# A change to a kernel

A Trainium2 kernel in Tile for eight cores. Each change is traced through the code before it is run; then its result is given, and at the end why.

## The reference

~~~python
import math
import jax, jax.numpy as jnp
from jax import lax
import numpy as np
D_MODEL = 1024
BATCH = 1
SEQ = 512
DEPTH = 1
HEAD_DIM = 64
SWA_HEADS = 8
SWA_KV_HEADS = 2
SWA_GROUP = SWA_HEADS // SWA_KV_HEADS
WINDOW = 128
DIFF_HEADS = 4
DIFF_VDIM = 2 * HEAD_DIM
BLOCK = 128
D_FF = 2816
CONV_WIDTH = 3
RMS_EPS = 1e-6
NEG_INF = -1e30
SWA_Q = SWA_HEADS * HEAD_DIM
SWA_KV = SWA_KV_HEADS * HEAD_DIM
DIFF_QK = DIFF_HEADS * 2 * HEAD_DIM
DIFF_V = DIFF_HEADS * DIFF_VDIM
IN_COLS = SWA_Q + 2 * SWA_KV + 2 * DIFF_QK + DIFF_V + 2 * D_MODEL
kernel_name = "hybrid_swa_sink_diffattn_alibi_convffn_adaln"
def _rmsnorm(x, g):
    xf = x.astype(jnp.float32)
    y = xf * lax.rsqrt(jnp.mean(xf * xf, axis=-1, keepdims=True) + RMS_EPS)
    return (y * g.astype(jnp.float32)).astype(x.dtype)
def _alibi_slopes(n):
    return jnp.array([2.0 ** (-8.0 * (i + 1) / n) for i in range(n)], dtype=jnp.float32)
def _sliding_window_attention(q, k, v, sinks, slopes):
    b, s, _, d = q.shape
    nb = s // BLOCK
    qb = q.reshape(b, nb, BLOCK, SWA_KV_HEADS, SWA_GROUP, d)
    def with_prev(t):
        tb = t.reshape(b, nb, BLOCK, SWA_KV_HEADS, d)
        prev = jnp.concatenate([jnp.zeros_like(tb[:, :1]), tb[:, :-1]], axis=1)
        return jnp.concatenate([prev, tb], axis=2)
    kb, vb = with_prev(k), with_prev(v)
    scores = jnp.einsum('bnqkgd,bnskd->bnkgqs', qb, kb).astype(jnp.float32) * (d ** -0.5)
    qi = jnp.arange(BLOCK)[:, None]
    kj = jnp.arange(2 * BLOCK)[None, :]
    delta = qi + BLOCK - kj
    key_pos = jnp.arange(nb)[:, None, None] * BLOCK - BLOCK + kj[None]
    valid = (delta >= 0) & (delta < WINDOW) & (key_pos >= 0)
    bias = -slopes[:, :, None, None] * delta.astype(jnp.float32)
    scores = jnp.where(valid[None, :, None, None], scores + bias, NEG_INF)
    sink = jnp.broadcast_to(sinks.astype(jnp.float32).reshape(SWA_KV_HEADS, SWA_GROUP, 1, 1),
                            scores.shape[:-1] + (1,))
    probs = jax.nn.softmax(jnp.concatenate([scores, sink], axis=-1), axis=-1)[..., :-1]
    out = jnp.einsum('bnkgqs,bnskd->bnqkgd', probs.astype(v.dtype), vb)
    return out.reshape(b, s, SWA_HEADS * d)
def _diff_attention(q, k, v, lam, lam_init, subln_g, slopes):
    b, s = q.shape[:2]
    nb = s // BLOCK
    qb = jnp.moveaxis(q.reshape(b, nb, BLOCK, DIFF_HEADS, 2, HEAD_DIM), 1, 0)
    key_pos = jnp.arange(s)
    scale = HEAD_DIM ** -0.5
    def block_fn(args):
        qblk, n = args
        scores = jnp.einsum('bqhmd,bshmd->bhmqs', qblk, k).astype(jnp.float32) * scale
        q_pos = n * BLOCK + jnp.arange(BLOCK)
        delta = q_pos[:, None] - key_pos[None, :]
        scores = scores - slopes[:, None, None, None] * delta.astype(jnp.float32)
        scores = jnp.where(delta >= 0, scores, NEG_INF)
        p = jax.nn.softmax(scores, axis=-1)
        a = p[:, :, 0] - lam * p[:, :, 1]
        return jnp.einsum('bhqs,bshe->bqhe', a.astype(v.dtype), v)
    out = lax.map(block_fn, (qb, jnp.arange(nb)))
    out = jnp.moveaxis(out, 0, 1).reshape(b, s, DIFF_HEADS, DIFF_VDIM)
    out = _rmsnorm(out, subln_g) * (1.0 - lam_init)
    return out.reshape(b, s, DIFF_V)
def _conv_ffn(h, w_up, conv_w, conv_b, w_down):
    u = h @ w_up
    a, g = jnp.split(u, 2, axis=-1)
    s = a.shape[1]
    ap = jnp.pad(a, ((0, 0), (CONV_WIDTH - 1, 0), (0, 0)))
    a = ap[:, 0:s] * conv_w[0] + ap[:, 1:s + 1] * conv_w[1] + ap[:, 2:s + 2] * conv_w[2] + conv_b
    return (jax.nn.gelu(a, approximate=False) * g) @ w_down
def setup_float32(seed: int = 0) -> dict:
    key = jax.random.key(0)
    ks = jax.random.split(key, 20)
    nrm = lambda k, shape, s: jax.random.normal(k, shape, jnp.float32) * s
    D = D_MODEL
    return {
        "x": nrm(ks[0], (BATCH, SEQ, D), 1.0),
        "c": nrm(ks[1], (BATCH, D), 1.0),
        "w_ada": nrm(ks[2], (DEPTH, D, 6 * D), 0.5 * D ** -0.5),
        "b_ada": nrm(ks[3], (DEPTH, 6 * D), 0.02),
        "norm1_g": 1.0 + nrm(ks[4], (DEPTH, D), 0.02),
        "w_in": nrm(ks[5], (DEPTH, D, IN_COLS), D ** -0.5),
        "swa_sinks": nrm(ks[6], (DEPTH, SWA_HEADS), 1.0),
        "diff_lambda": nrm(ks[7], (DEPTH, 4, HEAD_DIM), 0.1),
        "diff_subln_g": 1.0 + nrm(ks[8], (DEPTH, DIFF_VDIM), 0.02),
        "w_branch_swa": nrm(ks[9], (DEPTH, SWA_Q, D), SWA_Q ** -0.5),
        "w_branch_diff": nrm(ks[10], (DEPTH, DIFF_V, D), DIFF_V ** -0.5),
        "w_out": nrm(ks[11], (DEPTH, D, D), D ** -0.5),
        "norm2_g": 1.0 + nrm(ks[12], (DEPTH, D), 0.02),
        "w_up": nrm(ks[13], (DEPTH, D, 2 * D_FF), D ** -0.5),
        "conv_w": nrm(ks[14], (DEPTH, CONV_WIDTH, D_FF), CONV_WIDTH ** -0.5),
        "conv_b": nrm(ks[15], (DEPTH, D_FF), 0.02),
        "w_down": nrm(ks[16], (DEPTH, D_FF, D), D_FF ** -0.5),
        "final_g": 1.0 + nrm(ks[17], (D,), 0.02),
    }
def reference_float32(x, c, w_ada, b_ada, norm1_g, w_in, swa_sinks, diff_lambda, diff_subln_g,
              w_branch_swa, w_branch_diff, w_out, norm2_g, w_up, conv_w, conv_b, w_down, final_g):
    b, s, _ = x.shape
    sizes = [SWA_Q, SWA_KV, SWA_KV, DIFF_QK, DIFF_QK, DIFF_V, D_MODEL, D_MODEL]
    points = [int(p) for p in np.cumsum(sizes)[:-1]]
    slopes_swa = _alibi_slopes(SWA_HEADS).reshape(SWA_KV_HEADS, SWA_GROUP)
    slopes_diff = _alibi_slopes(DIFF_HEADS)
    cs = jax.nn.silu(c)
    for l in range(DEPTH):
        mod = cs @ w_ada[l] + b_ada[l]
        shift1, scale1, gate1, shift2, scale2, gate2 = [m[:, None, :] for m in jnp.split(mod, 6, axis=-1)]
        h = _rmsnorm(x, norm1_g[l]) * (1.0 + scale1) + shift1
        proj = h @ w_in[l]
        qa, ka, va, qd, kd, vd, ga, gd = jnp.split(proj, points, axis=-1)
        out_a = _sliding_window_attention(
            qa.reshape(b, s, SWA_HEADS, HEAD_DIM),
            ka.reshape(b, s, SWA_KV_HEADS, HEAD_DIM),
            va.reshape(b, s, SWA_KV_HEADS, HEAD_DIM),
            swa_sinks[l], slopes_swa)
        lam_init = 0.8 - 0.6 * math.exp(-0.3 * l)
        lp = diff_lambda[l].astype(jnp.float32)
        lam = jnp.exp(jnp.sum(lp[0] * lp[1])) - jnp.exp(jnp.sum(lp[2] * lp[3])) + lam_init
        out_d = _diff_attention(
            qd.reshape(b, s, DIFF_HEADS, 2, HEAD_DIM),
            kd.reshape(b, s, DIFF_HEADS, 2, HEAD_DIM),
            vd.reshape(b, s, DIFF_HEADS, DIFF_VDIM),
            lam, lam_init, diff_subln_g[l], slopes_diff)
        merged = (jax.nn.sigmoid(ga) * (out_a @ w_branch_swa[l])
                  + jax.nn.sigmoid(gd) * (out_d @ w_branch_diff[l]))
        x = x + gate1 * (merged @ w_out[l])
        h2 = _rmsnorm(x, norm2_g[l]) * (1.0 + scale2) + shift2
        x = x + gate2 * _conv_ffn(h2, w_up[l], conv_w[l], conv_b[l], w_down[l])
    return _rmsnorm(x, final_g)
_drawn_inputs = setup_float32
def setup_float32(seed=0):
    import zlib
    import numpy as np
    out = dict(_drawn_inputs(seed))
    spreads = {}
    factors = {'norm1_g': 8.0,
     'swa_sinks': 100.505,
     'diff_lambda': 3.973,
     'diff_subln_g': 27.309,
     'norm2_g': 8.0,
     'conv_b': 22.233,
     'final_g': 24.826}
    for name, (base, spread) in spreads.items():
        noise = np.random.default_rng([zlib.crc32(name.encode()), seed]).standard_normal(out[name].shape)
        drawn = base * np.exp(spread * noise) if base else spread * noise
        out[name] = __import__('jax').numpy.asarray(drawn.astype(out[name].dtype))
    for name, factor in factors.items():
        out[name] = (out[name] * factor).astype(out[name].dtype)
    return out
def setup_inputs():
    return {k: jnp.asarray(v).astype(jnp.bfloat16) for k, v in setup_float32(0).items()}
def reference(**inputs):
    out = reference_float32(**{k: v.astype(jnp.float32) for k, v in inputs.items()})
    return jax.tree.map(lambda v: v.astype(jnp.bfloat16), out)
~~~

## The kernel

This version passes the check below. Parts that the changes do not touch are left out, as marked.

~~~python
import ml_dtypes
import numpy as np
from concourse import mybir, bass
import concourse.tile as tile
BF = mybir.dt.bfloat16
F16 = mybir.dt.float16
F32 = mybir.dt.float32
ALU = mybir.AluOpType
ACTF = mybir.ActivationFunctionType
GROUPS = [list(range(8))]
EPS = 1e-6
ALL8 = ("core_a", "core_b", "hbm")
def input_shard_spec():
    return {
        "c": (None, ALL8),
        "w_ada": (None, ALL8, None),
        "norm2_g": (None, ALL8),
        "final_g": (ALL8,),
        "swa_sinks": (None, ("core_b", "hbm")),
        "w_branch_swa": (None, None, ALL8),
        "w_branch_diff": (None, None, ALL8),
        "w_out": (None, None, ALL8),
        "w_down": (None, None, ALL8),
    }
# ... lines 25 to 37 left out
def kernel(tc, ins, outs):
# ... lines 39 to 61 left out
    ):
        T = lambda shape, dt, name: sb.tile(shape, dt, name=name)
# ... lines 64 to 70 left out
        g_modc = T([128, 8, 8], F32, "g_modc")
# ... lines 72 to 76 left out
        xs = [T([128, 1024], BF, f"x{b}") for b in range(4)]
        wada1 = T([128, 2048], BF, "wada1")
        wada2 = T([128, 4096], BF, "wada2")
# ... lines 80 to 91 left out
        wdn = T([128, 8, 3, 128], BF, "wdn")
# ... lines 93 to 95 left out
        fgb = T([128, 128], BF, "fgb")
        idf = T([128, 128], F32, "idf")
        order, queued = [], []
        def after(inst, dep, cls):
            tc.add_manual_dep(
                inst.ins, dep.ins.name, mybir.DependencyInfo(cls, mybir.DependencyReason.DATA), reason="dma pacing")
        def D(o, i, small=False, depth=3):
            inst = nc.sync.dma_start(o, i)
            if order:
                after(inst, order[-1], mybir.DependencyClass.NoSync)
            order.append(inst)
            if not small:
                if len(queued) >= depth:
                    after(inst, queued[-depth], mybir.DependencyClass.Sync)
                queued.append(inst)
            return inst
        DA = nc.scalar.dma_start
        nc.vector.memset(rows[:], 0.0)
        nc.vector.memset(wdn[:, 7, :, :], 0.0)
        ncol = T([128, 4], F32, "ncol")
# ... lines 116 to 125 left out
        def load_rest():
# ... lines 127 to 140 left out
            for g in range(2):
                D(wg[:, :, g, :], w_in_v[:, :, bass.ds(pid * 128 + 2304 + 1024 * g, 128)])
            D(wada2[:, 0:3072], w_ada[:, 2048:5120])
            D(wba[:], ins["w_branch_swa"][0].rearrange("(k p) c -> p k c", p=128))
            D(wbd[:], ins["w_branch_diff"][0].rearrange("(k p) c -> p k c", p=128))
            D(wo[:], ins["w_out"][0].rearrange("(k p) c -> p k c", p=128))
            uoff = nc.s_assert_within(nc.sync.snap(pid * 384 - (pid >> 2) * ((pid >> 1) & 1) * (pid & 1) * 256), 0, 2432)
            D(rowsb[0:3, :], ins["conv_w"][0][:, bass.ds(uoff, 384)], True)
            D(rowsb[3:4, :], ins["conv_b"][:, bass.ds(uoff, 384)], True)
            wupv = w_up.rearrange("p k (g c) -> p k g c", g=2)
            for g in range(2):
                for k in (0, 4):
                    D(wup[:, k:k + 4, g, :], wupv[:, k:k + 4, g, bass.ds(uoff, 384)], depth=2)
            D(wada2[:, 3072:4096], w_ada[:, 5120:6144], depth=2)
            wd = ins["w_down"][0]
            wdv = wd[0:2688, :].rearrange("(r p t) c -> p r (t c)", r=7, t=3)
            for r, n in ((0, 4), (4, 3)):
                D(wdn[:, r:r + n, :, :].rearrange("p r t c -> p r (t c)"), wdv[:, r:r + n, :], depth=1)
            D(wdn[86:128, 7, :, :].rearrange("p t c -> p (t c)"), wd[2690:2816, :].rearrange("(p t) c -> p (t c)", t=3))
            D(wdn[85:86, 7, 1:3, :].rearrange("p t c -> p (t c)"), wd[2688:2690, :].rearrange("(p t) c -> p (t c)", t=2))
            D(fgb[:], ins["final_g"][:].partition_broadcast(128))
        load_rest()
        idh = T([128, 128], F16, "idh")
        idb = T([128, 128], BF, "idb")
        nc.vector.tensor_copy(idh[:], idf[:])
        nc.vector.tensor_copy(idb[:], idf[:])
        ones = T([128, 128], F16, "ones")
        nc.vector.memset(ones[:], 1.0)
        acth = T([128, 3, 514], F16, "acth")
        def rsqrt_into(dst, ssq, n, w):
            t = wk.tile([128, w], F32, name="rsq_t", bufs=4)
            nc.vector.tensor_scalar(t[:], ssq, 1.0 / n, EPS, op0=ALU.mult, op1=ALU.add)
            nc.gpsimd.tensor_tensor(dst, t[:], ncol[:, 0:w], op=ALU.pow)
        with tc.collective(replica_groups=GROUPS, shared_outs=[t[:] for t in shared], sems=len(shared)) as cc:
            sems = list(cc.sems)
            def send(dst, src):
                s = sems.pop(0)
                inc = cc.remote_dma_broadcast_einops(dst[:], src, remote_sem=s, repeat="R p f -> S p R f")
                cc.wait_inc(s, inc, acquire=[dst[:]])
            def split(pay, ssq):
                nc.vector.tensor_copy(pay[:, 256:258], ssq)
                nc.vector.tensor_tensor(pay[:, 258:260], ssq, pay[:, 256:258], op=ALU.subtract)
            def total(dst, g):
                nc.vector.tensor_reduce(
                    dst[:], g[:, :, 256:260].rearrange("p r (l b) -> p b r l", l=2), axis=mybir.AxisListType.XY, op=ALU.add)
            first = len(nc.cur_bb.bb.instructions)
            one1 = T([1, 1], BF, "one1")
            nc.vector.memset(one1[:], 1.0)
            ps_c0 = ptr.tile([128, 1], F32, name="tr")
            nc.tensor.matmul(ps_c0[:], crow[:], one1[:], start=True, stop=True)
            th = T([128, 1], F32, "th")
            nc.scalar.activation(th[:], ps_c0[:], ACTF.Tanh, scale=0.5)
            cs = T([128, 1], F32, "cs")
            nc.vector.scalar_tensor_tensor(cs[:], th[:], 1.0, ps_c0[:], op0=ALU.add, op1=ALU.mult)
            cs2 = T([128, 2], BF, "cs2")
            nc.vector.tensor_scalar(cs2[:, 0:1], cs[:], 0.5, None, op0=ALU.mult)
            nc.vector.scalar_tensor_tensor(cs2[:, 1:2], cs[:], 0.5, cs2[:, 0:1], op0=ALU.mult, op1=ALU.subtract)
            def part(w, c0, n, dst):
                ps = ptr.tile([128, n, 2], F32, name="tr")
                for c in range(n):
                    nc.tensor.matmul(ps[:, c, :], w[:, 128 * (c0 + c):128 * (c0 + c) + 128], cs2[:], start=True, stop=True)
                t = T([128, n], F32, f"part{n}")
                nc.vector.tensor_reduce(t[:], ps[:], axis=mybir.AxisListType.X, op=ALU.add)
                send(dst, t[:])
            def whole(dst, g, n, b0):
                t = T([128, n], F32, f"whole{n}")
                nc.vector.tensor_reduce(t[:], g[:].rearrange("p r c -> p c r"), axis=mybir.AxisListType.X, op=ALU.add)
                nc.vector.tensor_tensor(dst, t[:], col[:, b0:b0 + n], op=ALU.add)
            def warm(n, src, width=512):
                for _ in range(n):
                    ps = psc.tile([128, width], F32, name="sc")
                    nc.tensor.matmul(ps[:], src[:, 0:128], src[:, 0:width], start=True, stop=True)
            hT = T([128, 8, 512], F16, "hT")
            hq = T([128, 8, 256], F16, "hq")
            qd_sb = T([128, 256], F16, "qd")
            qa_sb = T([128, 256], F16, "qa")
            kd_sb = T([128, 512], F16, "kd")
            ka_sb = T([128, 512], F16, "ka")
            v_sb = T([128, 4, 192], F16, "v")
            gate = [[T([128, 256], F16, f"gate{i}{g}") for g in range(2)] for i in range(2)]
            sq_junk = T([128, 2, 512], BF, "sqj")
            mod1 = T([128, 16], F32, "mod1")
            G1 = T([128, 8], F32, "G1")
            r1 = T([128, 4], F32, "r1")
            ssq = T([128, 4, 2], F32, "ssq")
            tot = T([128, 4], F32, "tot")
            psts = {}
            def stats_s(b):
                xb = xs[b]
                nc.scalar.activation(sq_junk[:, 0, :], xb[:, 0:512], ACTF.Square, scale=1.0 / 32, accum_out=ssq[:, b, 0:1])
            def stats_v(b):
                xb = xs[b]
                nc.vector.tensor_tensor_reduce(
                    sq_junk[:, 1, :], xb[:, 512:1024], xb[:, 512:1024], 1.0 / 1024, EPS, ALU.mult, ALU.add, ssq[:, b, 1:2])
                nc.vector.tensor_tensor(tot[:, b:b + 1], ssq[:, b, 0:1], ssq[:, b, 1:2], op=ALU.add)
                nc.gpsimd.tensor_tensor(r1[:, b:b + 1], tot[:, b:b + 1], ncol[:, 0:1], op=ALU.pow)
            def turn(b):
                if b % 2 == 0:
                    psts[b // 2] = [ptr.tile([128, 4, 256], F16, name="tr") for _ in range(2)]
                pst = psts[b // 2]
                xr = wk.tile([128, 1024], F16, name="xr")
                nc.vector.tensor_scalar(xr[:], xs[b][:], r1[:, b:b + 1], None, op0=ALU.mult)
                o = 128 * (b % 2)
                for c in range(8):
                    nc.tensor.transpose(pst[c // 4][:, c % 4, o:o + 128], xr[:, 128 * c:128 * c + 128], idh[:])
            def hidden(h, cs):
                for c in cs:
                    o = hT[:, c, 256 * h:256 * h + 256]
                    i = psts[h][c // 4][:, c % 4, :]
                    if c >= 4:
                        nc.scalar.activation(o, i, ACTF.Identity, scale=G1[:, c:c + 1], bias=mod1[:, c:c + 1])
                    else:
                        nc.vector.tensor_scalar(o, i, G1[:, c:c + 1], mod1[:, c:c + 1], op0=ALU.mult, op1=ALU.add)
            def own_cols(h, ks=(0, 4)):
                for k in ks:
                    nc.vector.tensor_copy(hq[:, k:k + 4, 128 * h:128 * h + 128], hT[:, k:k + 4, bass.ds(qoff[h], 128)])
            def proj_kd(h):
                s = slice(256 * h, 256 * h + 256)
                ps = pmm.tile([128, 256], F32, name="mm")
                for k in (0, 4, 1, 5, 2, 6, 3, 7):
                    nc.tensor.matmul(ps[:], wkd[:, k, :], hT[:, k, s], start=(k == 0), stop=(k == 7))
                nc.scalar.copy(kd_sb[:, s], ps[:])
            kas = {}
            def ka_mm(h):
                ps = kas[h] = pmm.tile([128, 256], F32, name="mm")
                for k in range(8):
                    nc.tensor.matmul(ps[:], wka[:, k, :, :], hT[:, k, 256 * h:256 * h + 256], start=(k == 0), stop=(k == 7))
            def ka_copy(h):
                nc.vector.tensor_copy(ka_sb[:, 256 * h:256 * h + 256], kas[h][:])
            def proj_q(dst, w, s):
                ps = pmm.tile([128, s.stop - s.start], F32, name="mm")
                for k in range(8):
                    nc.tensor.matmul(ps[:], w[:, k, :], hq[:, k, s], start=(k == 0), stop=(k == 7))
                nc.scalar.mul(dst[:, s], ps[:], -0.125)
            def proj_v(h, copy, bs=(0, 1)):
                for b in bs:
                    ps = pmm.tile([128, 192], F32, name="mm")
                    for k in range(8):
                        nc.tensor.matmul(
                            ps[:], hT[:, k, 256 * h + 128 * b:256 * h + 128 * b + 128], wv[:, k, :], start=(k == 0), stop=(k == 7))
                    copy(v_sb[:, 2 * h + b, :], ps[:])
            def gates(h, g):
                ps = pmm.tile([128, 256], F32, name="mm")
                for k in range(8):
                    nc.tensor.matmul(ps[:], wg[:, k, g, :], hT[:, k, 256 * h:256 * h + 256], start=(k == 0), stop=(k == 7))
                return lambda: nc.scalar.activation(gate[h][g][:], ps[:], ACTF.Tanh, scale=0.5)
# ... lines 287 to 290 left out
            def attention_constants():
                nc.vector.tensor_scalar(nsnk[:], snk[:], -1.0, None, op0=ALU.mult)
                lprod = T([128, 2, 64], F32, "lprod")
                lsum = T([128, 2], F32, "lsum")
                for i in range(2):
                    nc.vector.tensor_tensor_reduce(
                        lprod[:, i, :], lamr[:, 2 * i, :], lamr[:, 2 * i + 1, :], 1.0, 0.0, ALU.mult, ALU.add, lsum[:, i:i + 1])
                lexp = T([128, 2], F32, "lexp")
                nc.scalar.activation(lexp[:], lsum[:], ACTF.Exp)
                nc.vector.scalar_tensor_tensor(nlam[:], lexp[:, 1:2], -0.2, lexp[:, 0:1], op0=ALU.add, op1=ALU.subtract)
            def norm_columns():
                ps_r2 = ptr.tile([128, 2], BF, name="tr")
                nc.tensor.transpose(ps_r2[:], rows2[:], idb[0:2, 0:2])
                nc.vector.tensor_copy(col2[:], ps_r2[:])
                nc.vector.tensor_scalar(slg[:], col2[:, 1:2], 0.8, None, op0=ALU.mult)
            class Attention:
                def __init__(self, h):
# ... lines 308 to 320 left out
                    self.negm, self.l, self.z, self.es = (
                        wk.tile([128, n], F32, name=i) for i, n in (("negm", 4), ("l", 4), ("z", 4), ("es", 2)))
                    self.P, self.dg, self.ps, self.pt, self.s = {}, {}, {}, {}, {}
                def scores(self, u):
                    q, k, nb, init, n = self.units[u]
                    self.ps[u] = psc.tile([128, n], F32, name="sc")
                    nc.tensor.matmul(self.ps[u][:], q, k, start=True, stop=True)
                def soft_v(self, u):
                    q, k, nb, init, n = self.units[u]
                    s = self.s[u] = wk.tile([128, 512], F32, name="s", bufs=3)
                    negm = self.negm[:, u:u + 1]
                    nc.vector.tensor_tensor_reduce(s[:, 0:n], self.ps[u][:], nb, 1.0, init, ALU.add, ALU.min, negm)
                def soft_s(self, u):
                    n, s, negm = self.units[u][4], self.s[u], self.negm[:, u:u + 1]
                    p = self.P[u] = wk.tile([128, 512], F16, name=f"p{u}")
                    nc.scalar.activation(p[:, 0:n], s[:, 0:n], ACTF.Exp, scale=-1.0, bias=negm, accum_out=self.l[:, u:u + 1])
                    if u >= 2:
                        nc.scalar.activation(self.es[:, u - 2:u - 1], nsnk[:, u - 2:u - 1], ACTF.Exp, scale=-1.0, bias=negm)
                def diag(self, us):
# ... lines 340 to 345 left out
                    for u in us:
                        d = self.dg[u] = wk.tile([128, 128], F16, name="dg", bufs=6)
# ... lines 348 to 351 left out
                def turned(self, us, scalar):
                    n = self.nd if us[0] == 0 else self.na
                    ps = psc.tile([128, n // 128, 128], F32, name="sc")
                    for kb in range(n // 128):
                        for i, u in enumerate(us):
                            nc.tensor.matmul(
                                ps[:, kb, :], self.P[u][:, 128 * kb:128 * kb + 128], self.dg[u][:],
                                start=(i == 0), stop=(i == len(us) - 1))
                    pt = self.pt[us[0]] = wk.tile([128, 4, 128], F16, name="pt", bufs=3)
                    (nc.scalar.copy if scalar else nc.vector.tensor_copy)(pt[:, 0:n // 128, :], ps[:])
                def value_d(self):
                    ps, n = ptr.tile([128, 128], F32, name="tr"), self.nd // 128
                    for kb in range(n):
                        nc.tensor.matmul(ps[:], self.pt[0][:, kb, :], v_sb[:, kb, 64:192], start=(kb == 0), stop=(kb == n - 1))
                    osq = wk.tile([128, 128], F32, name="osq")
                    oss = wk.tile([128, 1], F32, name="oss")
                    nc.scalar.activation(osq[:], ps[:], ACTF.Square, accum_out=oss[:])
                    self.od = wk.tile([128, 128], F16, name="od")
                    nc.vector.tensor_copy(self.od[:], ps[:])
                    rr = self.rr = wk.tile([128, 1], F32, name="rr")
                    rsqrt_into(rr[:], oss[:], 128, 1)
                def value_a(self):
                    ps, n = ptr.tile([128, 128], F32, name="tr"), self.na // 128
                    for kb in range(n):
                        for e in range(2):
                            nc.tensor.matmul(
                                ps[64 * e:64 * e + 64, :], v_sb[:, self.ka0 // 128 + kb, 0:64], self.pt[2 + e][:, kb, :],
                                start=(kb == 0), stop=(kb == n - 1))
                    nc.scalar.copy(self.pay[:, 0:128], ps[:])
                def finish_d(self):
                    dr = wk.tile([128, 128], F16, name="dg", bufs=6)
                    nc.vector.tensor_scalar(dr[:], idh[:], self.rr[:], None, op0=ALU.mult)
                    ps = ptr.tile([128, 128], F32, name="tr")
                    nc.tensor.matmul(ps[:], self.od[:], dr[:], start=True, stop=True)
                    nc.vector.tensor_scalar(self.pay[:, 128:256], ps[:], slg[:], None, op0=ALU.mult)
            bps = {}
            def branch_mm(h, g):
                ps = bps[h, g] = pmm.tile([128, 2, 128], F32, name="mm")
                for k in range(4):
                    rhs = g_att[h][:, :, 128 * g:128 * g + 128].rearrange("p (j r) c -> p r j c", j=2)[:, k]
                    nc.tensor.matmul(ps[:], (wba, wbd)[g][:, k, :], rhs, start=(k == 0), stop=(k == 3))
            def branch(h):
                t = []
                for g in range(2):
                    tt = wk.tile([128, 256], F16, name=f"br{g}")
                    nc.vector.scalar_tensor_tensor(
                        tt[:], gate[h][g][:], 1.0, bps[h, g][:].rearrange("p j c -> p (j c)"), op0=ALU.add, op1=ALU.mult)
                    t.append(tt)
                mg = T([128, 256], F16, f"mg{h}")
                nc.vector.tensor_tensor(mg[:], t[0][:], t[1][:], op=ALU.add)
                send(g_mrg[h], mg[:])
            onesf = T([128, 128], F32, "onesf")
            nc.vector.memset(onesf[:], 1.0)
            g1h = T([128, 1], F32, "g1h")
            G2 = T([128, 1], F32, "G2")
            cw = T([128, 3, 4], F32, "cw")
            sh2h = T([128, 8], F16, "sh2h")
            upb = T([128, 6], F32, "upb")
            cbp = T([128, 3], F32, "cbp")
            g2b = T([128, 128], F32, "g2b")
            x1T = T([128, 512], BF, "x1T")
            xT = T([128, 512], BF, "xT")
            x1r = T([128, 4, 128], BF, "x1r")
            ops = {}
            def out_mm(h):
                ps = pmm.tile([128, 256], F32, name="mm")
                for k in range(8):
                    nc.tensor.matmul(ps[:], wo[:, k, :], g_mrg[h][:, k, :], start=(k == 0), stop=(k == 7))
                ops[h] = ps
            def out_proj(h):
                s = slice(256 * h, 256 * h + 256)
                ps = ops[h]
                nc.vector.scalar_tensor_tensor(x1T[:, s], ps[:], g1h[:], xT[:, s], op0=ALU.mult, op1=ALU.add)
                pay = T([128, 260], BF, f"x1p{h}")
                nc.scalar.activation(pay[:, 0:256], x1T[:, s], ACTF.Identity, scale=G2[:])
                sqs = wk.tile([128, 256], BF, name="x1sqb")
                nc.vector.tensor_tensor(sqs[:], x1T[:, s], x1T[:, s], op=ALU.mult)
                ps_s = ptr.tile([128, 2], F32, name="tr")
                for b in range(2):
                    nc.tensor.matmul(ps_s[:, b:b + 1], sqs[:, 128 * b:128 * b + 128], ones[:, 0:1], start=True, stop=True)
                split(pay, ps_s[:])
                send(g_x1[h], pay[:])
            r2b = [T([128, 256], F32, "r2b0"), T([128, 256], F16, "r2b1")]
            h2 = hT[:, :, 0:256].bitcast(BF)
            r2s = {}
            def norm2(h):
                tot = wk.tile([128, 2], F32, name="n2t")
                total(tot, g_x1[h])
                r2s[h] = T([128, 2], F32, f"n2r{h}")
                rsqrt_into(r2s[h][:], tot[:], 1024, 2)
            def spread(h):
                ps = ptr.tile([128, 256], F32, name="tr")
                for b in range(2):
                    d = wk.tile([128, 128], F32, name="dgf")
                    nc.vector.tensor_scalar(d[:], idf[:], r2s[h][:, b:b + 1], None, op0=ALU.mult)
                    nc.tensor.matmul(ps[:, 128 * b:128 * b + 128], onesf[:], d[:], start=True, stop=True)
                nc.scalar.copy(r2b[h][:], ps[:])
            actT = [[T([128, 256], BF, f"act{i}{t}") for t in range(3)] for i in range(2)]
            ups = {}
            def up_mm(h, t, between=None):
                pss = ups[h, t] = []
                for pool, name in ((pmm, "mm"), (psc, "sc")):
                    g = len(pss)
                    if g and between:
                        between()
                    ps = pool.tile([128, 256], F32, name=name)
                    for k in range(8):
                        x = g_x1[0][:, k, 0:256] if h == 0 else h2[:, k, :]
                        nc.tensor.matmul(ps[:], wup[:, k, g, t:384:3], x, start=(k == 0), stop=(k == 7))
                    pss.append(ps)
            c0s, ges, ggs = {}, {}, {}
            def up_a(h, t):
                a = acth[:, t, 256 * h + 2:256 * h + 258]
                if h == 0:
                    nc.vector.tensor_tensor(a, ups[h, t][0][:], r2b[0][:], op=ALU.mult)
                else:
                    nc.scalar.copy(a, ups[h, t][0][:])
                c0s[h, t] = wk.tile([128, 256], F16, name="c0")
                if h == 0:
                    nc.scalar.mul(c0s[h, t][:], a, cw[:, t, 2:3])
                else:
                    nc.vector.tensor_scalar(c0s[h, t][:], a, cw[:, t, 2:3], None, op0=ALU.mult)
            def up_b(h, t):
                o = 256 * h
                c1 = wk.tile([128, 256], F16, name="c1")
                nc.vector.scalar_tensor_tensor(
                    c1[:], acth[:, t, o + 1:o + 257], cw[:, t, 1:2], c0s[h, t][:], op0=ALU.mult, op1=ALU.add)
                c2 = wk.tile([128, 256], F16, name="c2")
                nc.vector.scalar_tensor_tensor(
                    c2[:], acth[:, t, o:o + 256], cw[:, t, 0:1], c1[:], op0=ALU.mult, op1=ALU.add)
                ges[h, t] = wk.tile([128, 256], F16, name="ge")
                nc.scalar.activation(ges[h, t][:], c2[:], ACTF.Gelu, bias=cbp[:, t:t + 1])
                ggs[h, t] = ups[h, t][1]
                if h == 0:
                    ggs[h, t] = wk.tile([128, 256], F32, name="gg")
                    nc.vector.tensor_tensor(ggs[h, t][:], ups[h, t][1][:], r2b[0][:], op=ALU.mult)
            def up_c(h, t):
                nc.vector.scalar_tensor_tensor(
                    actT[h][t][:], ggs[h, t][:], upb[:, 3 + t:4 + t], ges[h, t][:], op0=ALU.add, op1=ALU.mult)
                send(g_act[h][t], actT[h][t][:])
            def scale_h2(c):
                (nc.vector if c < 4 else nc.gpsimd).tensor_tensor(
                    h2[:, c:c + 2, :], g_x1[1][:, c:c + 2, 0:256],
                    r2b[1][:].unsqueeze(1).broadcast_to([128, 2, 256]), op=ALU.mult)
            dps = {}
            def down_mm(h, t):
                if t == 0:
                    dps[h] = [pmm.tile([128, 128], F32, name="mm") for _ in range(2)]
                for b in range(2):
                    for r in range(8):
                        nc.tensor.matmul(
                            dps[h][b][:], g_act[h][t][:, r, 128 * b:128 * b + 128], wdn[:, r, t, :],
                            start=(t == 0 and r == 0), stop=(t == 2 and r == 7))
            def down(h):
                pss = dps[h]
                t2 = wk.tile([128, 2, 128], F32, name="dn_t")
                for b in range(2):
                    nc.vector.tensor_tensor(t2[:, b, :], pss[b][:], g2b[:], op=ALU.mult)
                x2 = wk.tile([128, 2, 128], F32, name="x2")
                nc.vector.tensor_tensor(x2[:], t2[:], x1r[:, 2 * h:2 * h + 2, :], op=ALU.add)
                pay = T([128, 260], BF, f"fin{h}")
                nc.vector.tensor_tensor(
                    pay[:, 0:256].rearrange("p (b c) -> p b c", b=2), x2[:], fgb[:].unsqueeze(1).broadcast_to([128, 2, 128]), op=ALU.mult)
                junk = wk.tile([128, 128], F32, name="fjunk")
                fss = wk.tile([128, 2], F32, name="fss")
                for b in range(2):
                    nc.scalar.activation(junk[:], x2[:, b, :], ACTF.Square, accum_out=fss[:, b:b + 1])
                split(pay, fss[:])
                send(g_fin[h], pay[:])
            def final(h):
                tot = wk.tile([128, 2], F32, name="fnt")
                total(tot, g_fin[h])
                rf = wk.tile([128, 2], F32, name="fnr")
                rsqrt_into(rf[:], tot[:], 1024, 2)
                for b in range(2):
                    o = wk.tile([128, 8, 128], BF, name="fo", bufs=3)
                    src = g_fin[h][:, :, 128 * b:128 * b + 128]
                    row = 256 * h + 128 * b
                    nc.vector.tensor_scalar(o[:], src, rf[:, b:b + 1], None, op0=ALU.mult)
                    (nc.sync, nc.scalar)[b].dma_start(out[row:row + 128, :], o[:].rearrange("p r c -> p (r c)"))
            def own_x():
                ps = ptr.tile([128, 512], BF, name="tr")
                for b in range(4):
                    nc.vector.tensor_copy(xown[:, b, :], xs[b][:, bass.ds(doff, 128)])
                    nc.tensor.transpose(ps[:, 128 * b:128 * b + 128], xown[:, b, :], idb[:])
                nc.vector.tensor_copy(xT[:], ps[:])
            def second_mod():
                modb = T([128, 3, 8], F32, "modb")
                whole(modb[:].rearrange("p s c -> p (s c)"), g_modb, 24, 16)
                own = T([128, 3], F32, "own")
                nc.vector.tensor_copy(own[:], modb[:, :, bass.ds(pid_v, 1)].rearrange("p s o -> p (s o)"))
                nc.vector.tensor_scalar(g1h[:], own[:, 0:1], 0.5, None, op0=ALU.mult)
                nc.vector.scalar_tensor_tensor(G2[:], own[:, 2:3], 1.0, col2[:, 0:1], op0=ALU.add, op1=ALU.mult)
                nc.vector.tensor_copy(sh2h[:], modb[:, 1, :])
            def third_mod():
                modc = T([128, 8], F32, "modc")
                whole(modc[:], g_modc, 8, 40)
                own2 = T([128, 1], F32, "own2")
                nc.vector.tensor_copy(own2[:], modc[:, bass.ds(pid_v, 1)])
                dgg = T([128, 128], F32, "dgg")
                nc.vector.tensor_scalar(dgg[:], idf[:], own2[:], None, op0=ALU.mult)
                ops["dgg"] = dgg
            def third_mod_spread():
                dgg = ops["dgg"]
                ps = ptr.tile([128, 128], F32, name="tr")
                nc.tensor.matmul(ps[:], onesf[:], dgg[:], start=True, stop=True)
                nc.scalar.copy(g2b[:], ps[:])
            def conv_columns():
                ps = ptr.tile([128, 3, 4], BF, name="tr")
                for t in range(3):
                    nc.tensor.transpose(ps[:, t, :], rowsb[:, t:384:3], idb[0:4, 0:4])
                nc.vector.tensor_copy(cw[:], ps[:])
            def up_bias():
                ps = ptr.tile([128, 6], F32, name="tr")
                for g in range(2):
                    for t in range(3):
                        for k in range(8):
                            nc.tensor.matmul(
                                ps[:, 3 * g + t:3 * g + t + 1], wup[:, k, g, t:384:3], sh2h[:, k:k + 1],
                                start=(k == 0), stop=(k == 7))
                ops["upb"] = ps
            def up_bias_done():
                nc.vector.tensor_copy(upb[:], ops["upb"][:])
                nc.vector.tensor_reduce(cbp[:], cw[:, :, 0:3], axis=mybir.AxisListType.X, op=ALU.add)
                nc.vector.tensor_tensor(cbp[:], cbp[:], upb[:, 0:3], op=ALU.mult)
                nc.vector.tensor_tensor(cbp[:], cbp[:], cw[:, :, 3], op=ALU.add)
                nc.vector.tensor_scalar(acth[:, :, 0:2], upb[:, 0:3].unsqueeze(2).broadcast_to([128, 3, 2]), -1.0, None, op0=ALU.mult)
            def row_x1():
                ps = ptr.tile([128, 4, 128], BF, name="tr")
                for b in range(4):
                    nc.tensor.transpose(ps[:, b, :], x1T[:, 128 * b:128 * b + 128], idb[:])
                nc.vector.tensor_copy(x1r[:], ps[:])
            part(wada1, 0, 16, g_mod)
            warm(3, xs[0])
            stats_s(0)
            stats_v(0)
            stats_s(1)
            stats_v(1)
            col = T([128, 64], F32, "col")
            ps_rows = ptr.tile([128, 64], BF, name="tr")
            nc.tensor.transpose(ps_rows[:], rows[:], idb[0:64, 0:64])
            warm(1, xs[0])
            nc.scalar.copy(col[:], ps_rows[:])
            turn(0)
            turn(1)
            stats_s(2)
            whole(mod1[:], g_mod, 16, 0)
            nc.vector.scalar_tensor_tensor(G1[:], mod1[:, 8:16], 1.0, col[:, 48:56], op0=ALU.add, op1=ALU.mult)
            warm(2, xs[0])
            hidden(0, (0, 4, 1, 5))
            stats_v(2)
# ... lines 603 to 606 left out
            own_cols(0)
            warm(1, xs[0])
            proj_q(qd_sb, wqd, slice(0, 128))
            turn(2)
# ... lines 611 to 616 left out
            hidden(1, range(8))
            warm(1, xs[0])
            attention_constants()
            norm_columns()
# ... lines 621 to 626 left out
            proj_q(qd_sb, wqd, slice(128, 256))
            a0.turned((0, 1), False)
            a1.scores(0)
            a1.scores(1)
# ... lines 631 to 644 left out
            proj_v(0, nc.vector.tensor_copy)
            a1.turned((0, 1), True)
            a0.value_d()
            ka_mm(1)
            a0.diag((2, 3))
            a0.turned((2,), False)
            a0.turned((3,), True)
            ka_copy(1)
            proj_v(1, nc.scalar.copy, (0,))
            a0.value_a()
            a0.finish_d()
            send(g_att[0], a0.pay[:])
            a1.scores(2)
            a1.scores(3)
# ... lines 659 to 662 left out
            a1.soft_s(3)
            part(wada2, 0, 24, g_modb)
            a1.value_d()
            gate00 = gates(0, 0)
            gate01 = gates(0, 1)
            a1.diag((2, 3))
            a1.turned((2,), False)
            a1.turned((3,), True)
            gate00()
            gate10 = gates(1, 0)
            a1.value_a()
            a1.finish_d()
            send(g_att[1], a1.pay[:])
            gate01()
            gate10()
# ... lines 678 to 680 left out
            branch_mm(0, 0)
            branch_mm(0, 1)
            branch(0)
            gates(1, 1)()
            gjunk = T([128, 1], F32, "gjunk")
            nc.scalar.activation(gjunk[:], gate[1][1][:, 0:1], ACTF.Gelu)
            branch_mm(1, 0)
            branch_mm(1, 1)
            branch(1)
            part(wada2, 24, 8, g_modc)
            up_bias()
            out_mm(0)
            out_proj(0)
            up_bias_done()
            third_mod()
            third_mod_spread()
            out_mm(1)
            norm2(0)
            up_mm(0, 0, lambda: out_proj(1))
            spread(0)
            up_mm(0, 1)
            up_a(0, 0)
            norm2(1)
            up_b(0, 0)
            spread(1)
            up_mm(0, 2)
            up_a(0, 1)
            up_c(0, 0)
            for c in range(0, 8, 2):
                scale_h2(c)
            up_b(0, 1)
            up_a(0, 2)
            up_c(0, 1)
            up_mm(1, 0)
            up_b(0, 2)
            up_mm(1, 1)
            up_a(1, 0)
            up_c(0, 2)
            up_b(1, 0)
            row_x1()
            up_mm(1, 2)
            up_a(1, 1)
            up_c(1, 0)
            up_b(1, 1)
            for t in range(3):
                down_mm(0, t)
            up_a(1, 2)
            up_c(1, 1)
            up_b(1, 2)
            up_c(1, 2)
            down(0)
            for t in range(3):
                down_mm(1, t)
            down(1)
            final(0)
            final(1)
        last = {}
        for inst in nc.cur_bb.bb.instructions[first:]:
# ... lines 739 to 741 left out
            if e in last:
                tc.add_manual_dep(
# ... lines 744 to 747 left out
~~~

## The check

Each version is built for the chip and then run in the instruction-level simulator with its race detector on. The run must end, and the outputs must be finite and agree with the reference within bounds. A version can fail by a data race, a semaphore race, a deadlock, NaN or inf, wrong values, a read of memory that it has not written, or a refusal by the build. The simulator fills memory that was never written with NaN and refuses most reads of bytes that still belong to an earlier tile. Tile gives a tile its slot at its first write; tiles of one tag take their slots in the order in which the code first writes them, while other ready work may be reordered; a deadlock over slots is found when the kernel is built.

## Change 1, to the kernel above

~~~diff
--- before.py
+++ after.py
@@ -177,9 +177,9 @@
                 s = sems.pop(0)
                 inc = cc.remote_dma_broadcast_einops(dst[:], src, remote_sem=s, repeat="R p f -> S p R f")
                 cc.wait_inc(s, inc, acquire=[dst[:]])
-            def split(pay, ssq):
-                nc.vector.tensor_copy(pay[:, 256:258], ssq)
-                nc.vector.tensor_tensor(pay[:, 258:260], ssq, pay[:, 256:258], op=ALU.subtract)
+            def split(pay, ms):
+                nc.vector.tensor_scalar(pay[:, 256:258], ms, EPS / 8, None, op0=ALU.add)
+                nc.vector.scalar_tensor_tensor(pay[:, 258:260], ms, EPS / 8, pay[:, 256:258], op0=ALU.add, op1=ALU.subtract)
             def total(dst, g):
                 nc.vector.tensor_reduce(
                     dst[:], g[:, :, 256:260].rearrange("p r (l b) -> p b r l", l=2), axis=mybir.AxisListType.XY, op=ALU.add)
@@ -400,18 +400,17 @@
                 mg = T([128, 256], F16, f"mg{h}")
                 nc.vector.tensor_tensor(mg[:], t[0][:], t[1][:], op=ALU.add)
                 send(g_mrg[h], mg[:])
-            onesf = T([128, 128], F32, "onesf")
-            nc.vector.memset(onesf[:], 1.0)
+            over = T([128, 1], F16, "over")
+            nc.vector.memset(over[:], 1.0 / 1024)
             g1h = T([128, 1], F32, "g1h")
             G2 = T([128, 1], F32, "G2")
             cw = T([128, 3, 4], F32, "cw")
             sh2h = T([128, 8], F16, "sh2h")
             upb = T([128, 6], F32, "upb")
             cbp = T([128, 3], F32, "cbp")
-            g2b = T([128, 128], F32, "g2b")
+            g2b = T([128, 128], F16, "g2b")
             x1T = T([128, 512], BF, "x1T")
             xT = T([128, 512], BF, "xT")
-            x1r = T([128, 4, 128], BF, "x1r")
             ops = {}
             def out_mm(h):
                 ps = pmm.tile([128, 256], F32, name="mm")
@@ -428,23 +427,23 @@
                 nc.vector.tensor_tensor(sqs[:], x1T[:, s], x1T[:, s], op=ALU.mult)
                 ps_s = ptr.tile([128, 2], F32, name="tr")
                 for b in range(2):
-                    nc.tensor.matmul(ps_s[:, b:b + 1], sqs[:, 128 * b:128 * b + 128], ones[:, 0:1], start=True, stop=True)
+                    nc.tensor.matmul(ps_s[:, b:b + 1], sqs[:, 128 * b:128 * b + 128], over[:], start=True, stop=True)
                 split(pay, ps_s[:])
                 send(g_x1[h], pay[:])
-            r2b = [T([128, 256], F32, "r2b0"), T([128, 256], F16, "r2b1")]
+            r2b = [T([128, 256], F16, f"r2b{h}") for h in range(2)]
             h2 = hT[:, :, 0:256].bitcast(BF)
             r2s = {}
             def norm2(h):
                 tot = wk.tile([128, 2], F32, name="n2t")
                 total(tot, g_x1[h])
                 r2s[h] = T([128, 2], F32, f"n2r{h}")
-                rsqrt_into(r2s[h][:], tot[:], 1024, 2)
+                nc.gpsimd.tensor_tensor(r2s[h][:], tot[:], ncol[:, 0:2], op=ALU.pow)
             def spread(h):
                 ps = ptr.tile([128, 256], F32, name="tr")
                 for b in range(2):
-                    d = wk.tile([128, 128], F32, name="dgf")
-                    nc.vector.tensor_scalar(d[:], idf[:], r2s[h][:, b:b + 1], None, op0=ALU.mult)
-                    nc.tensor.matmul(ps[:, 128 * b:128 * b + 128], onesf[:], d[:], start=True, stop=True)
+                    d = wk.tile([128, 128], F16, name="dgf")
+                    nc.vector.tensor_scalar(d[:], idh[:], r2s[h][:, b:b + 1], None, op0=ALU.mult)
+                    nc.tensor.matmul(ps[:, 128 * b:128 * b + 128], ones[:], d[:], start=True, stop=True)
                 nc.scalar.copy(r2b[h][:], ps[:])
             actT = [[T([128, 256], BF, f"act{i}{t}") for t in range(3)] for i in range(2)]
             ups = {}
@@ -490,41 +489,38 @@
                     actT[h][t][:], ggs[h, t][:], upb[:, 3 + t:4 + t], ges[h, t][:], op0=ALU.add, op1=ALU.mult)
                 send(g_act[h][t], actT[h][t][:])
             def scale_h2(c):
-                (nc.vector if c < 4 else nc.gpsimd).tensor_tensor(
+                (nc.vector if c < 6 else nc.gpsimd).tensor_tensor(
                     h2[:, c:c + 2, :], g_x1[1][:, c:c + 2, 0:256],
                     r2b[1][:].unsqueeze(1).broadcast_to([128, 2, 256]), op=ALU.mult)
             dps = {}
             def down_mm(h, t):
                 if t == 0:
-                    dps[h] = [pmm.tile([128, 128], F32, name="mm") for _ in range(2)]
+                    dps[h] = [(pmm, psc)[h].tile([128, 128], F32, name=("mm", "sc")[h]) for _ in range(2)]
+                    for b in range(2):
+                        o = 256 * h + 128 * b
+                        nc.tensor.matmul(dps[h][b][:], x1T[:, o:o + 128], idb[:], start=True, stop=False)
                 for b in range(2):
                     for r in range(8):
                         nc.tensor.matmul(
                             dps[h][b][:], g_act[h][t][:, r, 128 * b:128 * b + 128], wdn[:, r, t, :],
-                            start=(t == 0 and r == 0), stop=(t == 2 and r == 7))
+                            start=False, stop=(t == 2 and r == 7))
             def down(h):
                 pss = dps[h]
-                t2 = wk.tile([128, 2, 128], F32, name="dn_t")
-                for b in range(2):
-                    nc.vector.tensor_tensor(t2[:, b, :], pss[b][:], g2b[:], op=ALU.mult)
-                x2 = wk.tile([128, 2, 128], F32, name="x2")
-                nc.vector.tensor_tensor(x2[:], t2[:], x1r[:, 2 * h:2 * h + 2, :], op=ALU.add)
                 pay = T([128, 260], BF, f"fin{h}")
-                nc.vector.tensor_tensor(
-                    pay[:, 0:256].rearrange("p (b c) -> p b c", b=2), x2[:], fgb[:].unsqueeze(1).broadcast_to([128, 2, 128]), op=ALU.mult)
                 junk = wk.tile([128, 128], F32, name="fjunk")
                 fss = wk.tile([128, 2], F32, name="fss")
                 for b in range(2):
-                    nc.scalar.activation(junk[:], x2[:, b, :], ACTF.Square, accum_out=fss[:, b:b + 1])
+                    nc.vector.tensor_tensor(pay[:, 128 * b:128 * b + 128], pss[b][:], fgb[:], op=ALU.mult)
+                    nc.scalar.activation(junk[:], pss[1 - b][:], ACTF.Square, scale=1.0 / 32, accum_out=fss[:, 1 - b:2 - b])
                 split(pay, fss[:])
                 send(g_fin[h], pay[:])
             def final(h):
                 tot = wk.tile([128, 2], F32, name="fnt")
                 total(tot, g_fin[h])
                 rf = wk.tile([128, 2], F32, name="fnr")
-                rsqrt_into(rf[:], tot[:], 1024, 2)
+                nc.gpsimd.tensor_tensor(rf[:], tot[:], ncol[:, 0:2], op=ALU.pow)
                 for b in range(2):
-                    o = wk.tile([128, 8, 128], BF, name="fo", bufs=3)
+                    o = wk.tile([128, 8, 128], BF, name="fo", bufs=4)
                     src = g_fin[h][:, :, 128 * b:128 * b + 128]
                     row = 256 * h + 128 * b
                     nc.vector.tensor_scalar(o[:], src, rf[:, b:b + 1], None, op0=ALU.mult)
@@ -548,13 +544,13 @@
                 whole(modc[:], g_modc, 8, 40)
                 own2 = T([128, 1], F32, "own2")
                 nc.vector.tensor_copy(own2[:], modc[:, bass.ds(pid_v, 1)])
-                dgg = T([128, 128], F32, "dgg")
-                nc.vector.tensor_scalar(dgg[:], idf[:], own2[:], None, op0=ALU.mult)
+                dgg = T([128, 128], F16, "dgg")
+                nc.vector.tensor_scalar(dgg[:], idh[:], own2[:], None, op0=ALU.mult)
                 ops["dgg"] = dgg
             def third_mod_spread():
                 dgg = ops["dgg"]
                 ps = ptr.tile([128, 128], F32, name="tr")
-                nc.tensor.matmul(ps[:], onesf[:], dgg[:], start=True, stop=True)
+                nc.tensor.matmul(ps[:], ones[:], dgg[:], start=True, stop=True)
                 nc.scalar.copy(g2b[:], ps[:])
             def conv_columns():
                 ps = ptr.tile([128, 3, 4], BF, name="tr")
@@ -576,11 +572,9 @@
                 nc.vector.tensor_tensor(cbp[:], cbp[:], upb[:, 0:3], op=ALU.mult)
                 nc.vector.tensor_tensor(cbp[:], cbp[:], cw[:, :, 3], op=ALU.add)
                 nc.vector.tensor_scalar(acth[:, :, 0:2], upb[:, 0:3].unsqueeze(2).broadcast_to([128, 3, 2]), -1.0, None, op0=ALU.mult)
-            def row_x1():
-                ps = ptr.tile([128, 4, 128], BF, name="tr")
-                for b in range(4):
-                    nc.tensor.transpose(ps[:, b, :], x1T[:, 128 * b:128 * b + 128], idb[:])
-                nc.vector.tensor_copy(x1r[:], ps[:])
+            def gate_down(engine, r, n):
+                w = wdn[:, r:r + n, :, :].rearrange("p r t c -> p (r t) c")
+                engine.tensor_tensor(w, w, g2b[:].unsqueeze(1).broadcast_to([128, 3 * n, 128]), op=ALU.mult)
             part(wada1, 0, 16, g_mod)
             warm(3, xs[0])
             stats_s(0)
@@ -684,40 +678,47 @@
             gates(1, 1)()
             gjunk = T([128, 1], F32, "gjunk")
             nc.scalar.activation(gjunk[:], gate[1][1][:, 0:1], ACTF.Gelu)
+            part(wada2, 24, 8, g_modc)
             branch_mm(1, 0)
             branch_mm(1, 1)
             branch(1)
-            part(wada2, 24, 8, g_modc)
             up_bias()
             out_mm(0)
-            out_proj(0)
-            up_bias_done()
             third_mod()
             third_mod_spread()
+            warm(2, xs[0])
+            out_proj(0)
             out_mm(1)
+            for r in range(4):
+                gate_down(nc.gpsimd, r, 1)
+            warm(2, xs[0])
+            out_proj(1)
+            warm(2, xs[0])
+            up_bias_done()
+            gate_down(nc.vector, 4, 2)
+            gate_down(nc.vector, 6, 2)
             norm2(0)
-            up_mm(0, 0, lambda: out_proj(1))
+            up_mm(0, 0)
             spread(0)
             up_mm(0, 1)
+            norm2(1)
             up_a(0, 0)
-            norm2(1)
-            up_b(0, 0)
             spread(1)
             up_mm(0, 2)
             up_a(0, 1)
-            up_c(0, 0)
+            up_b(0, 0)
             for c in range(0, 8, 2):
                 scale_h2(c)
+            up_c(0, 0)
+            up_a(0, 2)
             up_b(0, 1)
-            up_a(0, 2)
+            up_mm(1, 0)
             up_c(0, 1)
-            up_mm(1, 0)
             up_b(0, 2)
             up_mm(1, 1)
             up_a(1, 0)
             up_c(0, 2)
             up_b(1, 0)
-            row_x1()
             up_mm(1, 2)
             up_a(1, 1)
             up_c(1, 0)
~~~

### Trace

1. The diff in order.
   - `split` adds EPS/8 and takes mean squares.
   - `onesf` and `x1r` go; `over` (F16, 1/1024) is new; `g2b` becomes F16.
   - `out_proj` uses `over`. `r2b`, `dgf` and `dgg` become F16, with `ones`/`idh`.
   - `norm2` and `final` use a bare `pow`.
   - `scale_h2` gives chunk 4 to Vector.
   - `down_mm` opens with an identity matmul of `x1T`; h=1 moves to tag "sc".
   - `down` reads PSUM directly; `fo` gets 4 buffers.
   - `row_x1` goes; `gate_down` multiplies `wdn` in place.
   - The tail is reordered, with `part(wada2, 24, 8, g_modc)` earlier, extra `warm` calls, and `up_b` and `up_c` shifted.

2. Is the normalisation still the same number? `over` holds 2^-10, exact in F16, so `ps_s` is this core's sum over 1024. Each core sends hi = bf16(ms + EPS/8) and lo = (ms + EPS/8) − hi. `total` sums eight of each, giving mean + EPS. In `down`, `scale=1.0 / 32` inside Square gives 1/1024. `ncol[:, 0:2]` is the same exponent that `rsqrt_into` used at w=2, so the value agrees. `split` has at most one PSUM input per instruction (`ms`); `pay` is in SBUF and its columns 256:258 are written one line earlier.

3. Do the renamed operands have writers? `ones` and `idh` are filled right after `load_rest()`; `over` is memset before `out_proj` runs. The printed uses of `onesf`, `x1r` and `row_x1` are all removed. F16 `ones` times F16 `d` accumulates in F32. `r2b`, near a reciprocal rms, and `g2b`, a gate, lie within F16 range and lose about 2^-11, small beside the bf16 payloads.

4. Does gating the weights equal gating the product? `ps[i,j]` in `third_mod_spread` is the sum over k of `dgg[k,j]`, which is own2[j]: the gate for output column j on every partition. `wdn[p,r,t,c]` has c as the output column, so multiplying by `g2b[p,c]` scales column c. Trips: r=0,1,2,3 on GpSimd with views [128,3,128], then (4,2) and (6,2) on Vector with [128,6,128]. All eight r are covered once, and `g2b` no longer appears in `down`. The zeros of r=7 stay zero.

5. Could `gate_down` race with the loads or the matmuls? It reads and writes `wdn` regions written by the memset and the DMAs, and `down_mm` reads them later. These are all accesses to one tile, whose RAW and WAR waits Tile generates. GpSimd touches SBUF only. Input and output have identical addresses, and `tensor_tensor` has no two-port mode that splits one tensor, so the in-place form is sound.

6. Does the `x1T` seed survive accumulation? `matmul(dps, x1T[:, o:o+128], idb)` yields out[token, ch] = x1T[ch, token], the row layout wanted. For h=0, b=0, o=0; for h=1, b=1, o=384. It uses start=True; then t=0, r=0 through t=2, r=7 use start=False, with stop only on the last. The Trainium skill's PSUM page says a first matmul clears the written bits of its whole bank in the quadrants it covers. Each 512-byte tile is padded to its own bank, so neither b=0 nor b=1 clears the other. The seed is put in by TensorE, so its bits are set and later products add. x1 was bf16 before too.

7. Does `down` cover both halves? b=0: Vector pss[0], Scalar pss[1] into fss[:, 1:2]. b=1: Vector pss[1], Scalar pss[0] into fss[:, 0:1]. Both columns are written before `split`. Where the two engines want the same tile, Tile serialises them; otherwise the banks differ.

8. Can the "tr" slots deadlock? `up_bias` now holds one from its matmuls to `up_bias_done`, across `third_mod_spread`, `out_proj(0)` and `out_proj(1)`. The pool's count is unprinted, but `turn` needs two at once. With two, slot A is held, and slot B serves the spread, is freed by the copy to `g2b`, serves `ps_s` of h=0, is freed by its `split`, then serves h=1. Slots come from a free pool, so no later tile must take A. None of those readers waits on `up_bias_done`. It closes.

9. Do "mm" and "sc" still turn over? Assume two each. up_mm(0,2)'s first tile needs up_a(0,0), which is earlier. Its "sc" tile needs the `gg` read in up_b(0,0), later in the code but on Vector. Ahead of that on Vector are up_a(0,0), spread(1)'s diagonals and up_a(0,1), needing PE work only through up_mm(0,1). Scalar ahead of it needs spread(1)'s matmuls, issued before up_mm(0,2). No cycle. up_mm(1,0) needs up_b(0,1), which precedes it. down_mm(1,0)'s two "sc" tiles follow up_c(1,1) and up_c(1,2), the last readers of that tag. The `warm` tiles have no reader and only need freed slots.

10. Does "c0" now need more buffers? up_a(0,0) and up_a(0,1) precede up_b(0,0), so two live together; up_a(0,2) follows up_b(0,0), so again two. The `wk` default is unprinted, yet `l` of a0 and a1 overlap: a1.turned((0,1)) runs before a0.diag((2,3)), pointing to at least two. `ge` and `gg` never have more than one unread in the new order, apart from ordinary overlap.

11. Could the reordered sends cross cores badly? `sems.pop(0)` hands out one semaphore per send, and the order is identical on all eight cores; the count is unchanged. `g_modc` takes its data from local loads and `cs2` only, and the sends that stand before it in the code do not wait on it, so no core waits, ahead of its own `g_modc` send, on a peer that waits on it. `third_mod` precedes `out_proj(0)` on Vector, but every core has sent `g_modc` before it. `norm2(1)` follows `out_proj(1)` everywhere.

12. Are values read before written? `upb`, `cbp` and `acth[:, :, 0:2]` are written in `up_bias_done`, ahead of up_b(0,0). `r2b[1]` is written in spread(1), ahead of `scale_h2`. `g2b` precedes the first `gate_down`.

13. Space: `fo` gains 2048 bytes per partition, while `onesf` (512), `x1r` (1024), halved `g2b`, `r2b0` and `dgg` (1024 in all), and all buffers of `dn_t` and `x2` (1024 each) go. The sum falls.

14. No fault stands. The riskiest new access is `up_bias`'s PSUM tile held across three further "tr" tiles; it closes by slots coming from a free pool, with the `g2b` copy and the `split` reads releasing the other slot. Second is the "c0" pair, which rests on the unprinted `wk` count. The forecast is a pass.

Verdict before the run: it passes the check (chance of passing: 86 in 100).

### Result

The version passed the check.

## Why change 1 passed

A near version gave wrong values:

~~~text
AssertionError: relative error 6.430819e-01 > 2e-2
assert 0.6430818951778785 < 0.02
~~~

From that version to this one:

~~~diff
--- before.py
+++ after.py
@@ -490,5 +490,5 @@
                 send(g_act[h][t], actT[h][t][:])
             def scale_h2(c):
-                (nc.vector if c < 4 else nc.gpsimd).tensor_tensor(
+                (nc.vector if c < 6 else nc.gpsimd).tensor_tensor(
                     h2[:, c:c + 2, :], g_x1[1][:, c:c + 2, 0:256],
                     r2b[1][:].unsqueeze(1).broadcast_to([128, 2, 256]), op=ALU.mult)
@@ -496,5 +496,5 @@
             def down_mm(h, t):
                 if t == 0:
-                    dps[h] = [pmm.tile([128, 128], F32, name="mm") for _ in range(2)]
+                    dps[h] = [(pmm, psc)[h].tile([128, 128], F32, name=("mm", "sc")[h]) for _ in range(2)]
                     for b in range(2):
                         o = 256 * h + 128 * b
@@ -687,13 +687,16 @@
             third_mod()
             third_mod_spread()
-            gate_down(nc.gpsimd, 0, 1)
+            warm(2, xs[0])
             out_proj(0)
             out_mm(1)
+            for r in range(4):
+                gate_down(nc.gpsimd, r, 1)
+            warm(2, xs[0])
             out_proj(1)
+            warm(2, xs[0])
             up_bias_done()
             gate_down(nc.vector, 4, 2)
             gate_down(nc.vector, 6, 2)
             norm2(0)
-            warm(6, xs[0])
             up_mm(0, 0)
             spread(0)
@@ -701,15 +704,15 @@
             norm2(1)
             up_a(0, 0)
-            up_b(0, 0)
             spread(1)
             up_mm(0, 2)
             up_a(0, 1)
-            up_c(0, 0)
+            up_b(0, 0)
             for c in range(0, 8, 2):
                 scale_h2(c)
+            up_c(0, 0)
+            up_a(0, 2)
             up_b(0, 1)
-            up_a(0, 2)
+            up_mm(1, 0)
             up_c(0, 1)
-            up_mm(1, 0)
             up_b(0, 2)
             up_mm(1, 1)
@@ -717,9 +720,7 @@
             up_c(0, 2)
             up_b(1, 0)
-            gate_down(nc.gpsimd, 1, 1)
             up_mm(1, 2)
             up_a(1, 1)
             up_c(1, 0)
-            gate_down(nc.gpsimd, 2, 1)
             up_b(1, 1)
             for t in range(3):
@@ -727,5 +728,4 @@
             up_a(1, 2)
             up_c(1, 1)
-            gate_down(nc.gpsimd, 3, 1)
             up_b(1, 2)
             up_c(1, 2)
~~~

The place easiest to break is the in-place gating of `wdn`. The product with `g2b` has moved out of `down` and into the weights, so every block r must be multiplied before the first matmul that reads it. Here `for r in range(4): gate_down(nc.gpsimd, r, 1)` stands after `out_mm(1)`, and `gate_down(nc.vector, 4, 2)` and `gate_down(nc.vector, 6, 2)` follow `up_bias_done()`. All eight blocks are written in the code before `down_mm(0, 0)`, and Tile derives the waits from that code order.

The near version put `gate_down(nc.gpsimd, 3, 1)` after the loop `for t in range(3): down_mm(0, t)`. Block 3 was then read raw by all three t of h=0 and gated only for h=1. Tile saw a read followed by a write and kept that order, so there was no race, only wrong sums in the first 256 rows. This fits a relative error of 6.430819e-01, though the message names no rows. Blocks 1 and 2, gated late but before that loop, were sound.

The deciding rule comes from Tile's dependency tracking and the code: a read and a write of the same bytes of a tile keep their order as written, not as the mathematics needs it. The seed is safe because a TensorE matmul with `start=True` writes it.

On a chip. No chip run of this version is shown, and a pass in the simulator leaves that open.

The trace in hindsight. The forecast was right. Steps 4 and 5 decided it: all eight r are covered once, and "`down_mm` reads them later". That is the line the near version broke, but it got one clause, with no position checked for each block, and step 14 ranked the `up_bias` tile as riskier. Steps 8, 9 and 10 assumed unprinted buffer counts, and step 10's inference about `l` leans on the left-out `diag`; the result settles that the build found no slot deadlock and that the summed values stay in bounds.

To carry over. When a factor is moved from a result into an operand that is rewritten in place, check for each block that its rewrite stands in the code before the first read of that block. Tile will faithfully order a rewrite that was placed too late, giving wrong values without a race.
